# A change to a kernel

A Trainium2 kernel in raw Bass. Each change is traced through the code before it is run; then its result is given, and at the end why.

## The inputs

From the reference program:

~~~python
D_MODEL = 1024
BATCH = 1
SEQ = 512
DEPTH = 1
GRID_W = 64
CTX_LEN = 256
D_MIX = D_MODEL
D_FOURIER = D_MIX // 2
FOURIER_GROUPS = 4
FOURIER_GD = D_FOURIER // FOURIER_GROUPS
D_RG = D_MIX - D_FOURIER
RG_HEADS = 8
RG_HD = D_RG // RG_HEADS
D_IN = D_FOURIER + 2 * D_RG
CONV_W = 4
CONV_PAD_LO = 2
CONV_PAD_HI = CONV_W - 1 - CONV_PAD_LO
RG_C = 8.0
N_EXPERTS = 32
TOP_K = 4
D_FF = D_MODEL
SWIGLU_LIMIT = 7.0
SWIGLU_ALPHA = 1.702
MOE_BLOCK = 256
N_MOD = 6
EPS = 1e-6
kernel_name = 'hybrid_fourier_rglru_moe_dit'
_drawn_inputs = setup_inputs
def setup_inputs(seed: int = 0) -> dict:
    key = jax.random.key(seed)
    ks = jax.random.split(key, 32)
    def nrm(k, shape, scale):
        return jax.random.normal(k, shape, jnp.float32) * scale
    u = jax.random.uniform(ks[14], (DEPTH, 2, D_RG), jnp.float32, 0.9, 0.999)
    a0 = u ** (1.0 / RG_C)
    rg_lam = jnp.log(a0) - jnp.log1p(-a0)
    return {
        'x': nrm(ks[0], (BATCH, SEQ, D_MODEL), 1.0),
        'c': nrm(ks[1], (BATCH, D_MODEL), 1.0),
        'ctx': nrm(ks[2], (BATCH, CTX_LEN, D_MODEL), 1.0),
        'c_ctx': nrm(ks[3], (D_MODEL,), 1.0),
        'w_mod': nrm(ks[4], (DEPTH, D_MODEL, N_MOD * D_MODEL), 0.5 * D_MODEL ** -0.5),
        'b_mod': nrm(ks[5], (DEPTH, N_MOD * D_MODEL), 0.02),
        'g_norm_mix': 1.0 + nrm(ks[6], (DEPTH, D_MODEL), 0.02),
        'g_norm_ffn': 1.0 + nrm(ks[7], (DEPTH, D_MODEL), 0.02),
        'w_in': nrm(ks[8], (DEPTH, D_MODEL, D_IN), D_MODEL ** -0.5),
        'w_fourier': nrm(ks[9], (DEPTH, FOURIER_GROUPS, FOURIER_GD, FOURIER_GD), FOURIER_GD ** -0.5),
        'conv_w': nrm(ks[10], (DEPTH, CONV_W, D_RG), CONV_W ** -0.5),
        'conv_b': nrm(ks[11], (DEPTH, D_RG), 0.02),
        'rg_w_a': nrm(ks[12], (DEPTH, 2, RG_HEADS, RG_HD, RG_HD), RG_HD ** -0.5),
        'rg_b_a': nrm(ks[13], (DEPTH, 2, D_RG), 0.02),
        'rg_w_x': nrm(ks[15], (DEPTH, 2, RG_HEADS, RG_HD, RG_HD), RG_HD ** -0.5),
        'rg_b_x': nrm(ks[16], (DEPTH, 2, D_RG), 0.02),
        'rg_lam': rg_lam,
        'g_out_fourier': 1.0 + nrm(ks[17], (DEPTH, D_FOURIER), 0.02),
        'g_out_rg': 1.0 + nrm(ks[18], (DEPTH, D_RG), 0.02),
        'w_out': nrm(ks[19], (DEPTH, D_MIX, D_MODEL), D_MIX ** -0.5),
        'w_router': nrm(ks[20], (DEPTH, D_MODEL, N_EXPERTS), D_MODEL ** -0.5),
        'b_router': nrm(ks[21], (DEPTH, N_EXPERTS), 0.01),
        'w_gate_up': nrm(ks[22], (DEPTH, N_EXPERTS, D_MODEL, 2 * D_FF), D_MODEL ** -0.5),
        'b_gate_up': nrm(ks[23], (DEPTH, N_EXPERTS, 2 * D_FF), 0.01),
        'w_down': nrm(ks[24], (DEPTH, N_EXPERTS, D_FF, D_MODEL), D_FF ** -0.5),
        'b_down': nrm(ks[25], (DEPTH, N_EXPERTS, D_MODEL), 0.01),
        'g_final': 1.0 + nrm(ks[26], (D_MODEL,), 0.02),
    }
def setup_inputs(seed=0):
    import zlib
    import numpy as np
    out = dict(_drawn_inputs(seed))
    spreads = {}
    factors = {'g_norm_mix': 5.076,
     'g_norm_ffn': 3.339,
     'rg_b_a': 8.0,
     'rg_b_x': 8.0,
     'g_out_fourier': 6.766,
     'g_out_rg': 7.54,
     'b_router': 21.202,
     'b_gate_up': 22.649,
     'b_down': 64.0,
     'g_final': 7.827}
    for name, (base, spread) in spreads.items():
        noise = np.random.default_rng([zlib.crc32(name.encode()), seed]).standard_normal(out[name].shape)
        drawn = base * np.exp(spread * noise) if base else spread * noise
        out[name] = jnp.asarray(drawn.astype(out[name].dtype))
    for name, factor in factors.items():
        out[name] = (out[name] * factor).astype(out[name].dtype)
    return out
~~~

## The kernel

This version passes the check below. Parts that the changes do not touch are left out, as marked.

~~~python
import numpy as np
import concourse.bass as bass
from concourse import mybir
from contextlib import ExitStack
F32 = mybir.dt.float32
F32R = mybir.dt.float32r
BF16 = mybir.dt.bfloat16
I32 = mybir.dt.int32
U32 = mybir.dt.uint32
ALU = mybir.AluOpType
ACT = mybir.ActivationFunctionType
AX = mybir.AxisListType
P = 128
D = 1024
KD = D // P
NL, NC = 512, 256
TL, TC = NL // P, NC // P
DF = 512
DR = 512
GT = DF // P
RT = DR // P
# ... lines 22 to 25 left out
CH = 512
# ... lines 27 to 29 left out
CG = 2
# ... lines 31 to 33 left out
YW = D // CG
NS = (NL * TOPK - 1) // M
# ... lines 36 to 42 left out
KB = 1024
COLS = {}
_at = 0
for _name, _n in (("c", KD), ("c_ctx", KD), ("g_mix", KD), ("b_shift", KD), ("b_scale", KD),
                  ("conv_w", TAPS * RT), ("conv_b", RT), ("b_a", 2 * RT), ("b_x", 2 * RT),
                  ("lam", 2 * RT), ("g_f", GT), ("g_r", RT)):
    COLS[_name] = (_at, _at + _n)
    _at += _n
NCOL = _at
# ... lines 52 to 59 left out
def serpentine_order():
    t = np.arange(NL).reshape(NL // GRID_W, GRID_W)
    t[1::2] = t[1::2, ::-1]
    return t.reshape(-1)
def constants():
# ... lines 65 to 83 left out
    half = n[0:NL // 2]
    ang = 2 * np.pi * ((half[:, None] * n[None]) % NL) / NL
    dft = np.stack([np.cos(ang), np.sin(ang)])
    dft[1, 0] = 1 - 2 * (n % 2)
    return c, (dft / np.sqrt(NL)).astype(np.float32)
def build(nc, x, ctx, w_mod, b_mod, w_in, w_fourier, rg_w_a, rg_w_x, w_out, w_router, b_router,
          wgu, bias_rows, wd, g_norm_ffn, g_final, cols, cst, dft, out):
    h_dram = nc.dram_tensor("h_rows", (NL, D), F32, kind="Internal").ap()
    y_dram = nc.dram_tensor("out_parts", (NL * CG, YW), F32, kind="Internal").ap()
    with ExitStack() as stack:
        base = 16512
        RING = base
        SLOT = [RING + 16 * KB * i for i in range(6)]
        ZA = RING + 96 * KB
        ZB = ZA + 24 * KB
        ZD = ZB + 22 * KB
        ZX = ZD + 32 * KB
        SM = ZX + 16 * KB
        SBUF_END = 229344
        def at(name, shape, off, dt=F32):
            return nc.alloc_sbuf_tensor_at(name, shape, dt, offset=off)
# ... lines 105 to 111 left out
        ps = stack.enter_context(nc.psum_tensor("ps", [P, 8, 512], F32))
        def sem(name):
            return stack.enter_context(nc.semaphore(name))
        wm_first = [at("wm_0", [P, 2, 2 * D], ZD), at("wm_1", [P, 2, 2 * D], ZD + 16 * KB),
                    at("wm_2", [P, 2, 2 * D], SLOT[3]), at("wm_3", [P, 2, 2 * D], SLOT[4])]
        wm_rest = [at("wm_a", [P, KD, CH], ZD), at("wm_b", [P, KD, CH], ZD + 16 * KB)]
        x_in = at("x_in", [P, TL, D], ZX)
        c_in = at("c_in", [P, TC, D], ZB)
        xs_c = at("xs_c", [P, TC, D], ZB + 8 * KB)
        junk = at("junk", [P, D], ZB + 16 * KB)
        wf = at("wf", [P, GT, P], ZB + 20 * KB)
        xs_l = at("xs_l", [P, TL, D], SLOT[5])
        win = [at(f"win_{i}", [P, KD, CH], SLOT[(4, 1, 2)[i]]) for i in range(3)]
        hT_l = at("hT_l", [P, KD, NL], ZA)
        hT_c = at("hT_c", [P, KD, NC], ZA + 16 * KB)
        hT_l_hi = at("hT_l_hi", [P, KD, NL], SLOT[0], F32R)
        hT_l_lo = at("hT_l_lo", [P, KD, NL], ZA, F32R)
        hT_c_hi = at("hT_c_hi", [P, KD, NC], SLOT[5], F32R)
        hT_c_lo = at("hT_c_lo", [P, KD, NC], ZA + 16 * KB, F32R)
        win_hi = [at(f"win_hi_{i}", [P, KD, P], SLOT[3] + 4 * KB * i, F32R) for i in range(4)]
        win_lo = [at(f"win_lo_{i}", [P, KD, CH], SLOT[(4, 1, 2)[i]], F32R) for i in range(3)]
        gnf = at("gnf", [P, D], SLOT[5] + 12 * KB)
        bc = at("bc", [P, 4, D], ZX)
        mod_rows = at("mod_rows", [2, 2 * D], ZB)
        fold = [at("f_even", [P, GT, NL // 2], SLOT[5]), at("f_odd", [P, GT, NL // 2], SLOT[5] + 4 * KB)]
        upper = at("f_upper", [P, GT, NL // 2], SLOT[5] + 8 * KB)
        dft_sb = at("dft_sb", [P, 2, TL // 2, NL], SLOT[4])
        Y = at("Y", [P, 2, TL // 2, DF], ZA)
        catF = [at("catF_hi", [P, GT, NL], SLOT[5], F32R), at("catF_lo", [P, GT, NL], ZB, F32R)]
        NX = PAD_LO + NC + 1 + PAD_LO + NL + 1
        LAT0 = NC + 3
        xp = [at(f"xp_{i}", [P, NX], ZB + 3200 * i) for i in range(2)]
        cv = at("cv", [P, NX - 3], ZB + 6400)
        NB = NC + NL
        xc = at("xc", [P, RT, NB], ZB + 9600)
        gelu = at("gelu", [P, RT, NL], ZA + 16 * KB)
        Am = at("Am", [P, 2, RT, NB], SLOT[0])
        Um = at("Um", [P, 2, RT, NB], SLOT[1] + 8 * KB)
        Rm = at("Rm", [P, RT, NB], SLOT[3])
# ... lines 151 to 159 stand in the diff
        hT2 = [at(f"hT2_{i}", [P, KD, P], SLOT[5] + 4 * KB * i) for i in range(2)]
        junk2 = at("junk2", [P, D], SLOT[5] + 8 * KB)
        RA = ZX
        lg = at("lg", [P, TL, NE], RA)
        ex = at("ex", [P, TL, NE], RA + 512)
        msk = at("msk", [P, TL, NE], RA + 1536)
# ... lines 166 to 174 left out
        lgT = at("lgT", [NE, NL], RA + 5 * KB)
# ... lines 176 to 183 left out
        ring = at("ring", [P, NR, CK, 2, HF], SLOT[0])
        window = [at(f"window_{i}", [P, CK, 2, HF], w) for i, w in enumerate((ZD, ZD + 8 * KB, ZD + 16 * KB, ZD + 24 * KB))]
        xg = at("xg", [P, D], ZB + 16 * KB)
        bias_raw = at("bias_raw", [P, 3 * CH], ZB + 14 * KB)
        bias_w = at("bias_w", [P, 3 * CH], ZB + 8 * KB, F32R)
        gfin = at("gfin", [P, D], ZX + 8 * KB)
# ... lines 190 to 196 left out
        y_sb = at("y_sb", [P, TL, D], SLOT[0])
        o_sb = at("o_sb", [P, TL, D], SLOT[2])
        junk3 = at("junk3", [P, D], SLOT[3])
# ... lines 200 to 202 left out
        pc = small("pc", [P, NCOL])
        MM = at("MM", [P, GT, 2, P], SLOT[5] + 12 * KB)
# ... lines 205 to 210 left out
        rsf = small("rsf", [P, 4, TL])
# ... lines 212 to 237 left out
        def col(name):
            a, b = COLS[name]
            return pc[:, a:b]
# ... lines 241 to 245 left out
        ffn_gate = bc[:, 3, 0:YW]
# ... lines 247 to 249 left out
        wo_v = w_out.rearrange("(k p) n -> p k n", p=P)
        rows = lambda a: a.rearrange("(t p) d -> p t d", p=P)
        names = """ld_cols ld_cst ld_wf ld_ctx ld_x ld_wm0 ld_wm1 ld_wm2 ld_wm3 ld_win0 ld_win1 ld_win2 ld_wbd
            ld_zm0 ld_zm1 ld_bc ld_gnf ld_wo0 ld_wo1 ld_wr ld_bias dve_step act_step
            bias_hi csil_ready mod_done mod_copied mod_turned zeroed t_done t_by_act t_by_dve
            root_in film_ready bf_ready ssq_in xs_ready hl_by_act hl_by_dve
# ... lines 256 to 262 stand in the diff
            gate_free lg_turned dve_u slot_used moved_a moved_b meta_done at_done xt_done
            bias_used held g_ready act_ready sel_ready idx_ready cur_ready pick_ready s_sig aT_ready
            xT_ready o_copied gathered scattered ssq_out
            rt_out out_ready stored"""
        S = {n: sem(n) for n in names.split()}
        w_ld = [sem(f"w_loaded_{c}") for c in range(NCH)]
        def load_chunk(sp, c, e, p):
            s = bass.ds((p * NCH + c) & (NR - 1), 1)
            src = wgu[e, c, :, :] if c < NGU else wd[e, c - NGU, :, :]
            sp.dma_start(ring[:, s, :, :, :].rearrange("p s k g n -> p (s k g n)"), src).then_inc(w_ld[c], 16)
# ... lines 273 to 275 left out
        ROW_SUMS = (0, 1, 4, 5, 6, 7)
# ... lines 277 to 282 left out
        def pair(i):
            return ps[:, 2 * i:2 * i + 2, :].rearrange("p b n -> p (b n)")
        TC_U, TU = KD // 2, KD // 2 + KD
        def T_unit(u):
            if u < TC_U:
                return hT_c[:, 2 * u:2 * u + 2, :].rearrange("p k n -> p (k n)")
# ... lines 289 to 294 stand in the diff
            return win[i][:, :, cols_j], win_hi[j % 4], win_lo[i][:, :, cols_j]
        block = stack.enter_context(nc.Block())
        @block.sync
        def _(sp):
            def load(dst, src, name, n=16):
                sp.dma_start(dst, src).then_inc(S[name], 16)
            load(pc[:, :], cols, "ld_cols")
            load(csb[:, :], cst, "ld_cst")
            load(c_in[:, :, :], rows(ctx), "ld_ctx")
            load(x_in[:, :, :], rows(x), "ld_x")
            for i in range(4):
                load(wm_first[i][:, :, :], wm_v[:, 2 * i:2 * i + 2, 0:2 * D], f"ld_wm{i}")
            load(win[1][:, :, :], win_v[:, :, CH:2 * CH], "ld_win1")
            load(wf[:, :, :], w_fourier.rearrange("g i j -> i g j"), "ld_wf")
            sp.wait_ge(S["zeroed"], BC_ZERO)
            load(bc[0:1, :, :].rearrange("p a d -> p (a d)"), b_mod[2 * D:6 * D].partition_broadcast(1), "ld_bc")
            for i in range(8):
# ... lines 312 to 315 left out
                load(wm_rest[i % 2][:, :, :], wm_v[:, :, (4 + i) * CH:(5 + i) * CH], f"ld_zm{i % 2}")
                if i == 1:
                    load(win[2][:, :, :], win_v[:, :, 2 * CH:3 * CH], "ld_win2")
                    sp.wait_ge(S["zeroed"], WBD_ZERO)
                    for a, w in enumerate((rg_w_a, rg_w_x)):
                        v = w.rearrange("d (t s) i j -> s i (d t) j", s=2)
                        for h in range(2):
                            load(wbd[64 * h:64 * h + 64, a, :, 64 * h:64 * h + 64], v[h], "ld_wbd")
                if i == 2:
                    sp.wait_ge(S["mod_done"], 4)
                    load(win[0][:, :, :], win_v[:, :, 0:CH], "ld_win0")
                    load(wr[:, :, :], w_router.rearrange("(k p) e -> p k e", p=P), "ld_wr")
                    load(br[0:NE, 0:1], b_router.rearrange("(e o) -> e o", o=1), "ld_wr")
            sp.wait_ge(S["z_ready"], 7)
            load(wo[0][:, :, :], wo_v[:, 0:4, :], "ld_wo0")
            sp.wait_ge(S["f_done"], GT)
            load(dft_sb[:, 0, :, :], dft[0].rearrange("(m p) n -> p m n", p=P), "ld_wf")
            load(dft_sb[:, 1, :, :], dft[1].rearrange("(m p) n -> p m n", p=P), "ld_wf")
            sp.wait_ge(S["y_done"], 4)
# ... lines 335 to 359 stand in the diff
            sp.wait_ge(S["h_stored"], 16 * TL)
            sp.wait_ge(S["gathered"], 16)
            load_chunk(sp, 8, 0, 0)
            load_chunk(sp, 9, 0, 0)
            sp.wait_ge(S["table_ready"], 1)
            n = sp.value_load(n_items[0:1, 0:1], min_val=NE, max_val=NI)
            def last_item_ahead_of(i):
                return sp.value_load(before_i[0:1, bass.ds(i, 1)], min_val=0, max_val=NI)
            def load_expert(i, ahead, ahead_of_last):
                e = sp.value_load(order_i[0:1, bass.ds(i, 1)], min_val=0, max_val=NE - 1)
                for c in range(NCH):
# ... lines 371 to 377 left out
                    load_chunk(sp, c, e, i)
# ... lines 379 to 383 left out
            load(gfin[:, :], g_final.partition_broadcast(P), "ld_gnf")
# ... lines 385 to 393 left out
        def _(pool):
            nc.gpsimd.memset(wbd[:, :, :, :], 0.0).then_inc(S["zeroed"], 1)
            pool.wait_ge(S["ld_cst"], 16)
            nc.gpsimd.tensor_copy(beforeb[:, :], const("before"))
            nc.gpsimd.tensor_copy(onesb[:, :], ones).then_inc(S["bf_ready"], 1)
            pool.wait_ge(S["xs_ready"], TC + TL)
            nc.gpsimd.memset(bc[:, :, :], 0.0).then_inc(S["zeroed"], 1)
            def win_part(j):
                pool.wait_ge(S["win_hi_ready"], j + 1)
                raw, hi, lo = win_tile(j)
                nc.gpsimd.tensor_tensor(lo, raw, hi[:, :, :].bitcast(F32), ALU.subtract).then_inc(S["win_lo_ready"], 1)
# ... lines 405 to 407 left out
            for i in range(2):
                nc.gpsimd.memset(xp[i][:, 0:PAD_LO], 0.0)
                nc.gpsimd.memset(xp[i][:, PAD_LO + NC:PAD_LO + NC + 3], 0.0)
# ... lines 411 to 415 left out
            for k in range(KD):
                pool.wait_ge(S["hc_t"], k + 1)
                last = nc.gpsimd.tensor_tensor(hT_c_lo[:, k, :], hT_c[:, k, :], hT_c_hi[:, k, :].bitcast(F32), ALU.subtract)
            last.then_inc(S["hc_lo"], 1)
            for j in range(4, 12):
                win_part(j)
            for n in range(2 * RT):
                d, t = n // RT, n % RT
                pool.wait_ge(S["a_ready"], n + 1)
                if n == 0:
                    pool.wait_ge(S["conv_done"], RT)
# ... lines 427 to 441 stand in the diff
            pool.wait_ge(S["bias_ready"], 1)
            nc.gpsimd.memset(xg[:, :], 0.0).then_inc(S["xg_zero"], 1)
            pool.wait_ge(S["xg_zero"], 1)
            pool.wait_ge(S["h_stored"], 16 * TL)
            last_row = pool.to_reg(NL - 1)
            last_part = pool.to_reg(NL * CG - 1)
# ... lines 448 to 452 left out
            pool.wait_ge(S["x2_ready"], TL)
            pool.dma_start(y_dram.rearrange("(t p j) d -> p t (j d)", p=P, j=CG), xl[:, :, :]).then_inc(S["scattered"], 16)
# ... lines 455 to 475 left out
        def _(act):
            A = nc.scalar.activation
            act.wait_ge(S["ld_cols"], 16)
            a0 = COLS["c"][0]
            A(sp_t[:, 0:2, :].rearrange("p a b -> p (a b)"), pc[:, a0:a0 + 2 * KD], ACT.Sigmoid).then_inc(S["act_step"], 1)
            def norm(t0, t1, src, name):
                act.wait_ge(S[name], 16)
                for t in range(t0, t1):
                    if t:
                        act.wait_ge(S["ssq_in"], t)
                    A(junk[:, :], src[:, t - t0, :], ACT.Square, accum_out=ss[:, t:t + 1]).then_inc(S["ssq_in"], 1)
                act.wait_ge(S["ssq_in"], t1)
                A(ss[:, t0:t1], ss[:, t0:t1], ACT.Sqrt, bias=const("eps"), scale=1.0 / D).then_inc(S["root_in"], 1)
            act.wait_ge(S["ld_cst"], 16)
            norm(0, TC, c_in, "ld_ctx")
            norm(TC, TC + TL, x_in, "ld_x")
            def evac_T(u):
                act.wait_ge(S["t_done"], u + 1)
                A(T_unit(u), ps[:, u % 4, :], ACT.Copy).then_inc(S["t_by_act"], 1)
            for u in range(0, TU, 2):
                evac_T(u)
            def win_part(j):
# ... lines 498 to 503 left out
                raw, hi, lo = win_tile(j)
                A(hi[:, :, :], raw, ACT.Copy).then_inc(S["win_hi_ready"], 1)
# ... lines 506 to 510 left out
            for k in range(KD):
                A(hT_l_hi[:, k, :], hT_l[:, k, :], ACT.Identity, bias=sh[:, k, 0:1], scale=sc[:, k, 0:1]).then_inc(S["hl_by_act"], 1)
            for k in range(KD):
                A(hT_c_hi[:, k, :], hT_c[:, k, :], ACT.Identity, bias=sh[:, k, 1:2], scale=sc[:, k, 1:2]).then_inc(S["hc_hi"], 1)
            act.wait_ge(S["zeroed"], EDGES_ZERO)
            for t in range(RT):
# ... lines 517 to 519 left out
                A(xp[t % 2][:, PAD_LO:PAD_LO + NC], ps[:, t % 2, 0:NC], ACT.Copy)
                A(xp[t % 2][:, NC + 5:NC + 5 + NL], ps[:, 2 + t % 2, :], ACT.Copy).then_inc(S["xr_copied"], 1)
                win_part(4 + t)
            for t in range(RT):
                act.wait_ge(S["gr_done"], t + 1)
                win_part(8 + t)
                A(gelu[:, t, :], ps[:, 4 + t, :], ACT.Gelu_apprx_tanh).then_inc(S["gelu_done"], 1)
            act.wait_ge(S["sp_ready"], 1)
            A(sp_t[:, 2, :], sp_t[:, 1, :], ACT.Exp, scale=-1.0).then_inc(S["sp_ready"], 1)
            for g in range(GT):
                act.wait_ge(S["f_done"], g + 1)
                A(upper[:, g, :], ps[:, 4 + g, NL // 2:], ACT.Copy).then_inc(S["f_upper"], 1)
            for d in range(2):
                for t in range(RT):
                    n = 2 * (RT * d + t)
                    act.wait_ge(S["gate_mm"], n + 1)
                    if d == 1 and t == 0:
                        act.wait_ge(S["root_ready"], RT)
                        act.wait_ge(S["ix_ready"], 2 * RT)
                    A(Rm[:, t, :], pair(n % 2)[:, NC:NC + NB], ACT.Sigmoid,
                      bias=pc[:, COLS["b_a"][0] + RT * d + t:COLS["b_a"][0] + RT * d + t + 1]).then_inc(S["sig_done"], 1)
                    act.wait_ge(S["gate_mm"], n + 2)
                    A(Um[:, d, t, :], pair((n + 1) % 2)[:, NC:NC + NB], ACT.Sigmoid,
                      bias=pc[:, COLS["b_x"][0] + RT * d + t:COLS["b_x"][0] + RT * d + t + 1]).then_inc(S["sig_done"], 1)
                if d == 0:
                    act.wait_ge(S["sp_ready"], 3)
                for t in range(RT):
                    m = RT * d + t
                    act.wait_ge(S["sig_done"], 2 * m + 1)
                    A(Am[:, d, t, :], Rm[:, t, :], ACT.Exp, scale=nsp[:, 0, m:m + 1]).then_inc(S["a_ready"], 1)
                for t in range(RT):
# ... lines 551 to 582 stand in the diff
                if t:
                    act.wait_ge(S["ssq_ffn"], t)
                A(junk2[:, :], xl[:, t, :], ACT.Square, accum_out=ss[:, t:t + 1]).then_inc(S["ssq_ffn"], 1)
            def root_x2(t):
                act.wait_ge(S["ssq_ffn"], t + 1)
                A(rsf[:, 3, t:t + 1], ss[:, t:t + 1], ACT.Sqrt, bias=const("eps"), scale=1.0 / D).then_inc(S["rt_ffn"], 1)
            def copy_hT2(t):
# ... lines 590 to 592 left out
                A(hT2[t % 2][:, :, :].rearrange("p k n -> p (k n)"), pair(2 + t % 2), ACT.Copy).then_inc(S["ht_copied"], 1)
# ... lines 594 to 598 left out
            A(sh[:, :, 0], ps[:, 1, 256:256 + KD], ACT.Copy)
# ... lines 600 to 605 left out
            for t in range(TL):
                last = A(ex[:, t, :], lg[:, t, :], ACT.Exp, bias=rs8[:, t:t + 1])
            last.then_inc(S["ex_ready"], 1)
            for c in range(NW):
                act.wait_ge(w_ld[c], 16)
                A(window[c][:, :, :, :], ring_chunk(c, 0), ACT.Copy).then_inc(S["moved_a"], 1)
            def copy_aT(h, b):
                act.wait_ge(S["at_done"], 2 * b + 1 + h)
                A(aT[:, h, :, :].rearrange("p i n -> p (i n)"), ps[:, 3, h * GW:(h + 1) * GW], ACT.Copy).then_inc(S["aT_ready"], 1)
            def sigmoid(h, b):
                act.wait_ge(S["g_ready"], 2 * b + 1 + h)
                A(sg[:, :], gb[:, :], ACT.Sigmoid, scale=ALPHA).then_inc(S["s_sig"], 1)
            def move(c, p, b):
# ... lines 619 to 621 left out
                A(window[c % NW][:, :, :, :], ring_chunk(c, p), ACT.Copy).then_inc(S["moved_b"], 1)
            act.wait_ge(S["table_ready"], 1)
            n = act.value_load(n_items[0:1, 0:1], min_val=NE, max_val=NI)
            with act.Fori(0, NI) as b:
                with act.If(b < n):
                    p = act.value_load(item_p[0:1, bass.ds(b, 1)], min_val=0, max_val=NE - 1)
                    A(table_kept[:, :], ones[:, 0:1], ACT.Sigmoid)
# ... lines 629 to 636 left out
            def square_out(t):
# ... lines 638 to 640 left out
                A(junk3[:, :], y_sb[:, t, :], ACT.Square, accum_out=ss[:, t:t + 1]).then_inc(S["ssq_out"], 1)
            def root_out(t):
                act.wait_ge(S["ssq_out"], t + 1)
                A(rsf[:, 1, t:t + 1], ss[:, t:t + 1], ACT.Sqrt, bias=const("eps"), scale=1.0 / D).then_inc(S["rt_out"], 1)
# ... lines 645 to 648 left out
        def _(dve):
            V = nc.vector
            steps = [0]
            def link(ins):
                steps[0] += 1
                ins.then_inc(S["dve_step"], 1)
                dve.wait_ge(S["dve_step"], steps[0])
            dve.wait_ge(S["act_step"], 1)
            for s, name in enumerate(("c", "c_ctx")):
# ... lines 658 to 675 left out
            for q in range(4):
                V.tensor_copy(mod_rows[:, q * CH:(q + 1) * CH], ps[32 * q:32 * q + 2, 6, :]).then_inc(S["mod_copied"], 1)
# ... lines 678 to 687 left out
            for k in range(KD):
# ... lines 689 to 691 left out
                V.tensor_tensor(hT_l_lo[:, k, :], hT_l[:, k, :], hT_l_hi[:, k, :].bitcast(F32), ALU.subtract).then_inc(S["hl_by_dve"], 1)
            dve.wait_ge(S["mm_done"], 1)
            for s in range(2):
                last = V.tensor_copy(MM[:, :, s, :], ps[:, 6 + s, :].rearrange("p (g j) -> p g j", g=GT))
            last.then_inc(S["mm_copied"], 1)
            def z_chunk(i):
# ... lines 698 to 700 left out
                W, Z = wm_rest[i % 2], bc[:, i // 2, (i % 2) * CH:(i % 2 + 1) * CH]
# ... lines 702 to 708 left out
            for t in range(RT):
# ... lines 710 to 712 left out
                w = [pc[:, COLS["conv_w"][0] + RT * k + t:COLS["conv_w"][0] + RT * k + t + 1] for k in range(TAPS)]
                X = xp[t % 2]
                link(V.tensor_scalar(cv[:, :], X[:, 0:NX - 3], w[0], pc[:, COLS["conv_b"][0] + t:COLS["conv_b"][0] + t + 1], ALU.mult, ALU.add))
                for k in (1, 2):
                    link(V.scalar_tensor_tensor(cv[:, :], X[:, k:k + NX - 3], w[k], cv[:, :], ALU.mult, ALU.add))
                V.scalar_tensor_tensor(xc[:, t, 0:NC], X[:, 3:3 + NC], w[3], cv[:, 0:NC], ALU.mult, ALU.add)
                V.scalar_tensor_tensor(xc[:, t, NC:], X[:, 3 + LAT0:3 + LAT0 + NL], w[3], cv[:, LAT0:LAT0 + NL], ALU.mult, ALU.add
# ... lines 720 to 737 left out
            def f_fold(g0, g1):
# ... lines 739 to 742 left out
                for s, op in enumerate((ALU.add, ALU.subtract)):
# ... lines 744 to 752 left out
                last = V.tensor_copy(Y[:, i // 2, i % 2, :], ps[:, 4 + i, :])
                if i == 2:
                    link(last)
                    last = V.tensor_copy(Y[0:1, 1, 0, :], ps[0:1, 2, :])
                last.then_inc(S["y_copied"], 1)
            def ix(d):
# ... lines 759 to 770 stand in the diff
                    V.tensor_tensor(Um[:, d, t, :], Um[:, d, t, :], Rm[:, t, :], ALU.mult).then_inc(S["ix_ready"], 1)
            def scan(d):
                for t in range(RT):
                    a, u = Am[:, d, t, :], Um[:, d, t, :]
                    if t == 0:
                        dve.wait_ge(S["ix_ready"], 2 * RT * (d + 1))
                        if d == 1:
                            dve.wait_ge(S["a_ready"], 2 * RT)
                    if d == 0:
                        link(V.tensor_tensor_scan(u[:, 0:NC], a[:, 0:NC], u[:, 0:NC], 0.0, ALU.mult, ALU.add))
                        link(V.tensor_tensor_scan(u[:, NC:], a[:, NC:], u[:, NC:], u[:, NC - 1:NC], ALU.mult, ALU.add))
                    else:
                        link(V.tensor_tensor_scan(u[:, 0:NC][:, ::-1], a[:, 0:NC][:, ::-1], u[:, 0:NC][:, ::-1], 0.0, ALU.mult, ALU.add))
                        link(V.tensor_tensor_scan(u[:, NC:][:, ::-1], a[:, NC:][:, ::-1], u[:, NC:][:, ::-1], u[:, 0:1], ALU.mult, ALU.add))
            f_fold(0, 3)
            f_fold(3, 4)
# ... lines 787 to 807 stand in the diff
                V.tensor_tensor(Um[:, 0, t, NC:], Um[:, 0, t, NC:], gelu[:, t, :], ALU.mult).then_inc(S["rg_ready"], 1)
# ... lines 809 to 820 stand in the diff
            dve.wait_ge(S["ld_x"], 32)
# ... lines 822 to 828 stand in the diff
                dve.wait_ge(S["pr_read"], t + 1)
                V.tensor_tensor(xl[:, t, :], xl[:, t, :], Fb[:, t, :], ALU.add).then_inc(S["x2_ready"], 1)
            def ffn_norm(t):
                dve.wait_ge(S["rt_ffn"], t + 1)
                link(V.reciprocal(rsf[:, 3, t:t + 1], rsf[:, 3, t:t + 1]))
                V.scalar_tensor_tensor(h_sb[:, t, :], xl[:, t, :], rsf[:, 3, t:t + 1], bc[:, 2, :], ALU.mult, ALU.mult).then_inc(S["h_ready"], 1)
# ... lines 835 to 839 left out
            dve.wait_ge(S["rsf_ready"], 2)
# ... lines 841 to 851 left out
            V.tensor_copy(bc[M:P, 3, 0:YW], bc[M:P, 3, YW:D])
# ... lines 853 to 912 left out
            def split_gates():
                link(V.tensor_copy(meta[:, :, :, 2], gts[:, :, :]))
                link(V.tensor_tensor(gtr[:, :, :], gts[:, :, :], meta[:, :, :, 2], ALU.subtract))
                link(V.tensor_copy(meta[:, :, :, 3], gtr[:, :, :]))
                link(V.tensor_tensor(gts[:, :, :], gtr[:, :, :], meta[:, :, :, 3], ALU.subtract))
# ... lines 918 to 924 left out
            link(V.scalar_tensor_tensor(keys[:, :], ps[0:NE, 2, 0:NE], float(2 * NE), const("expert")[0:NE, :], ALU.mult, ALU.subtract))
            link(V.memset(keys[:, 0:1], -1000.0))
            link(V.scalar_tensor_tensor(place[:, 0:1], n_rows, float(2 * NE), const("index")[0:NE, :], ALU.mult, ALU.subtract))
# ... lines 928 to 937 left out
            for j in range(2, NL // M):
# ... lines 939 to 1027 left out
            def scaled(t):
                dve.wait_ge(S["rt_out"], t + 1)
                link(V.reciprocal(rsf[:, 1, t:t + 1], rsf[:, 1, t:t + 1]))
                V.scalar_tensor_tensor(o_sb[:, t, :], y_sb[:, t, :], rsf[:, 1, t:t + 1], gfin[:, :], ALU.mult, ALU.mult).then_inc(S["out_ready"], 1)
# ... lines 1032 to 1034 left out
        def _(pe):
            MMUL = nc.tensor.matmul
            pe.wait_ge(S["ld_cst"], 16)
            pe.wait_ge(S["csil_ready"], 1)
            def turn(u):
# ... lines 1040 to 1049 left out
                for i, (src, t, k) in enumerate(parts):
                    last = nc.tensor.transpose(ps[:, u % 4, i * P:(i + 1) * P], src[:, t, k * P:(k + 1) * P], ident)
                last.then_inc(S["t_done"], 1)
            def mod_rows_of(i):
                pe.wait_ge(S[f"ld_wm{i}"], 16)
                for k in (2 * i, 2 * i + 1):
                    for q in range(4):
                        last = MMUL(ps[32 * q:32 * q + 2, 6, :], csil[:, k, :], wm_first[i][:, k % 2, q * CH:(q + 1) * CH],
# ... lines 1058 to 1068 left out
            for s, name in enumerate(("cd", "neg_sd")):
                last = MMUL(ps[:, 6 + s, :], const(name), wf[:, :, :].rearrange("p g j -> p (g j)"), start=True, stop=True)
            last.then_inc(S["mm_done"], 1)
            def project(j, bank, h_hi, h_lo, n, waits=False):
                raw, hi, lo = win_tile(j)
                pe.wait_ge(S["win_lo_ready"], j + 1)
                for k in range(KD):
                    if waits:
                        pe.wait_ge(S["hl_by_dve"], k + 1)
                    MMUL(ps[:, bank, 0:n], hi[:, k, :], h_hi[:, k, :], start=(k == 0), stop=False)
                    MMUL(ps[:, bank, 0:n], hi[:, k, :], h_lo[:, k, :], start=False, stop=False)
                    last = MMUL(ps[:, bank, 0:n], lo[:, k, :], h_hi[:, k, :], start=False, stop=(k == KD - 1))
                return last
            def latents(j, bank, waits=False):
                return project(j, bank, hT_l_hi, hT_l_lo, NL, waits)
            def context(j, bank):
                return project(j, bank, hT_c_hi, hT_c_lo, NC)
# ... lines 1086 to 1096 left out
            for g in range(GT):
                pe.wait_ge(S["gelu_done"], g + 1)
                latents(8 + g, 4 + g).then_inc(S["f_done"], 1)
            def gates(d):
                for t in range(RT):
                    for a in range(2):
# ... lines 1103 to 1111 left out
                        v = pair(n % 2)
                        MMUL(v[:, NC:2 * NC], wbd[:, a, RT * d + t, :], xc[:, t, 0:NC], start=True, stop=True)
                        MMUL(v[:, 2 * NC:], wbd[:, a, RT * d + t, :], xc[:, t, NC:], start=True, stop=True).then_inc(S["gate_mm"], 1)
            def z_sum(j, i):
                if j >= 2:
                    pe.wait_ge(S["bc_ready"], j - 1)
                pe.wait_ge(S["z_ready"], i + 1)
                MMUL(ps[:, 2 + i % 2, :], ones, bc[:, i // 2, (i % 2) * CH:(i % 2 + 1) * CH], start=True, stop=True).then_inc(S["z_done"], 1)
# ... lines 1120 to 1122 left out
            for s in range(2):
                for m in range(TL // 2):
                    for g in range(GT):
                        last = MMUL(ps[:, 4 + 2 * s + m, g * P:(g + 1) * P], fold[s][:, g, m * P:(m + 1) * P], MM[:, g, s, :],
                                    start=True, stop=True)
                        if s and m == 0:
                            last = MMUL(ps[0:1, 2, g * P:(g + 1) * P], upper[:, g, 0:1], MM[:, g, 0, :], start=True, stop=True)
                    last.then_inc(S["y_done"], 1)
            pe.wait_ge(S["y_copied"], 4)
            pe.wait_ge(S["ld_wf"], 48)
            for g in range(GT):
                for s in range(2):
                    for m in range(TL // 2):
                        last = MMUL(ps[:, 4 + g, :], Y[:, s, m, g * P:(g + 1) * P], dft_sb[:, s, m, :],
                                    start=(m == 0 and s == 0), stop=(m == 1 and s == 1))
# ... lines 1138 to 1180 stand in the diff
                    pe.wait_ge(S["pr_read"], t + 2)
                else:
                    pe.wait_ge(S["ht_copied"], t - 1)
                for k in range(KD):
                    last = nc.tensor.transpose(pair(2 + t % 2)[:, k * P:(k + 1) * P], h_sb[:, t, k * P:(k + 1) * P], ident)
                    if k % 4 == 3:
                        last.then_inc(S["ht_done"], 1)
            def route(t):
                pe.wait_ge(S["ht_copied"], t + 1)
                for k in range(KD):
                    last = MMUL(ps[0:NE, lg_bank(t), t * P:(t + 1) * P], wr[:, k, :], hT2[t % 2][:, k, :], start=(k == 0), stop=(k == KD - 1))
                last.then_inc(S["lg_done"], 1)
            def shift_columns():
                pe.wait_ge(S["z_ready"], 4)
                for k in range(KD):
                    MMUL(ps[:, 1, 256 + k:257 + k], bc[:, 1, k * P:(k + 1) * P], ones[:, 0:1], start=True, stop=True)
            def route_shift():
                for k in range(KD):
                    MMUL(ps[0:NE, 0, 3 * P:3 * P + 1], wr[:, k, :], shift_col[:, k, :], start=(k == 0), stop=(k == KD - 1))
# ... lines 1200 to 1218 left out
            for t in range(TL):
                for u in range(t):
                    MMUL(ps[:, 1, t * NE:(t + 1) * NE], onesb[:, :], mskb[:, u, :], start=(u == 0), stop=False)
                MMUL(ps[:, 1, t * NE:(t + 1) * NE], beforeb[:, :], mskb[:, t, :], start=(t == 0), stop=True)
            for t in range(TL):
                MMUL(ps[:, 2, 0:NE], onesb[:, :], mskb[:, t, :], start=(t == 0), stop=(t == TL - 1))
            for t in range(TL):
                last = MMUL(ps[0:NE, 3, 0:1], mskb[:, t, :], onesb[:, 0:1], start=(t == 0), stop=(t == TL - 1))
            last.then_inc(S["pos_done"], 1)
            def slots_meta(v):
                pe.wait_ge(S["sel_ready"], v)
                for t in range(TL):
                    last = MMUL(ps[:, 7, 0:5], sel[:, t, :], metab[:, t, :], start=(t == 0), stop=(t == TL - 1))
                last.then_inc(S["meta_done"], 1)
            pe.wait_ge(S["tok_picked"], 1)
            for t in range(TL):
                last = MMUL(ps[:, 7, 8:10], sel[:, t, :], tokb[:, 2 * t:2 * t + 2], start=(t == 0), stop=(t == TL - 1))
            last.then_inc(S["tok_done"], 1)
            pe.wait_ge(S["place_ready"], 1)
            MMUL(ps[0:NE, 6, 0:NE], ones[0:NE, 0:NE], later[:, :], start=True, stop=True).then_inc(S["place_turned"], 1)
            pe.wait_ge(S["blocks_ready"], 1)
            MMUL(ps[0:NE, 4, 0:1], later[:, :], blocks[:, :], start=True, stop=True).then_inc(S["begin_done"], 1)
# ... lines 1241 to 1247 left out
            MMUL(ps[:, 5, 0:3 * NI + 2 * NE + 1], ones[0:NE, :], table[:, :], start=True, stop=True).then_inc(S["items_done"], 1)
# ... lines 1249 to 1251 left out
            def bias(bank):
                return MMUL(ps[:, bank, :], pick[:, :], bias_w[:, bank * CH:(bank + 1) * CH], start=True, stop=False)
            def gate_up(h, k0, k1, b):
                for k in range(k0, k1):
# ... lines 1256 to 1258 left out
                    for j in range(CG):
                        last = MMUL(ps[M * j:M * (j + 1), h, :].rearrange("m (g n) -> m g n", g=2), xT[:, k, :],
# ... lines 1261 to 1263 left out
            def down(h, k0, k1, b):
                for k in range(k0, k1):
# ... lines 1266 to 1269 left out
                    for y in range(CG):
                        last = MMUL(ps[M * y:M * (y + 1), 2, :], aT[:, h, i, M * j:M * (j + 1)],
# ... lines 1272 to 1304 left out
def expert_biases(b_gate_up, b_down):
    gu = np.asarray(b_gate_up)[0].reshape(NE, 2, 2, CG, GW).transpose(3, 0, 2, 1, 4).reshape(CG, NE, 2 * CH)
    dn = np.asarray(b_down)[0].reshape(NE, CG, YW).transpose(1, 0, 2)
    rows = np.concatenate([gu, dn], axis=2).reshape(CG * NE, 3 * CH)
    return np.ascontiguousarray(np.concatenate([rows, rows]))
# ... lines 1310 to 1344 left out
~~~

## The check

Each version is built for the chip and then run in the instruction-level simulator with its race detector on. The run must end, and the outputs must be finite and agree with the reference within bounds. A version can fail by a data race, a semaphore race, a deadlock, NaN or inf, wrong values, a read of memory that it has not written, or a refusal by the build. The simulator fills memory that was never written with NaN and refuses most reads of bytes that still belong to an earlier tile.

## Change 1, to the kernel above

~~~diff
--- before.py
+++ after.py
@@ -151,9 +151,10 @@
         Qm = [at(f"Qm_{i}", [P, NB], ZB + 3200 * i) for i in range(2)]
         sqF = at("sqF", [P, GT, NL], ZB + 9600)
         wo = [at("wo_f", [P, GT, D], ZD), at("wo_r", [P, RT, D], ZD + 16 * KB)]
-        wo_hi = [at("wo_f_hi", [P, 2, GT, CH], SLOT[3], F32R), at("wo_r_hi", [P, 2, RT, CH], SLOT[0], F32R)]
-        wo_lo = [at("wo_f_lo", [P, GT, D], ZD, F32R), at("wo_r_lo", [P, RT, D], ZD + 16 * KB, F32R)]
-        catR = [at("catR_hi", [P, RT, NL], ZA + 16 * KB, F32R), at("catR_lo", [P, 2, RT, NB], SLOT[1] + 8 * KB, F32R)]
+        wo_f_hi = at("wo_f_hi", [P, 2, GT, CH], ZA, F32R)
+        wo_f_lo = at("wo_f_lo", [P, GT, D], ZD, F32R)
+        catR = at("catR", [P, RT, NL], ZA + 16 * KB)
+        x_raw = at("x_raw", [P, TL, D], SLOT[3])
         xl = at("xl", [P, TL, D], ZA)
         Fb = at("Fb", [P, TL, D], SLOT[4])
         h_sb = at("h_sb", [P, TL, D], SLOT[4])
@@ -256,7 +257,7 @@
             hc_hi hc_t hc_lo hl_t win_hi_ready win_lo_ready mm_done mm_copied xr_done xr_copied conv_done
             gr_done gelu_done f_done f_upper f_copied gate_mm sig_done z_ready z_done bc_ready y_done y_copied
             dft_done cf_copied ssf_done sp_ready ix_ready a_ready th_ready q_ready w_ready root_ready
-            rg_ready sqr_ready ssr_done root_heads rsf_ready cf_lo catR_hi_ready catR_lo_ready
+            rg_ready sqr_ready ssr_done root_heads rsf_ready cf_lo catR_ready
             wo_hi_ready wo_lo_ready pf_done pf_copied pr_done pr_read x2_ready ssq_ffn rt_ffn lg_copied
             h_ready h_stored blocks_ready place_ready place_turned begin_done ended_ready items_done ht_done ht_copied lg_done
             tok_picked tok_done m8_ready ex_ready mask_ready pos_done table_ready xg_zero bias_ready
@@ -289,6 +290,8 @@
             return hT_l[:, u - TC_U, :]
         def lg_bank(t):
             return 2 if t == TL - 1 else 0
+        def fourier_pair(t):
+            return pair((2, 3, 1, 2)[t])
         def win_tile(j):
             i = (1, 2, 0)[j // 4]
             cols_j = slice((j % 4) * P, (j % 4 + 1) * P)
@@ -335,25 +338,25 @@
             load(gnf[:, :], g_norm_ffn.partition_broadcast(P), "ld_gnf")
             sp.wait_ge(S["z_ready"], 8)
             load(wo[1][:, :, :], wo_v[:, 4:8, :], "ld_wo1")
-            sp.wait_ge(S["dft_done"], GT)
-            load(xl[:, :, :], rows(x), "ld_x")
+            sp.wait_ge(S["ix_ready"], 4 * RT)
+            load(x_raw[:, :, :], rows(x), "ld_x")
             sp.wait_ge(S["ssf_done"], 1)
             load(bias_raw[:, :], bias_rows, "ld_bias")
             def store_h(t):
                 sp.wait_ge(S["h_ready"], t + 1)
                 sp.dma_start(h_dram[t * P:(t + 1) * P, :], h_sb[:, t, :]).then_inc(S["h_stored"], 16)
-            sp.wait_ge(S["pf_done"], TL)
+            sp.wait_ge(S["ssr_done"], 1)
+            for c in range(4):
+                load_chunk(sp, c, 0, 0)
+            store_h(0)
+            store_h(1)
+            load_chunk(sp, 4, 0, 0)
+            load_chunk(sp, 5, 0, 0)
+            sp.wait_ge(S["x2_ready"], 2)
             load_chunk(sp, 6, 0, 0)
             load_chunk(sp, 7, 0, 0)
-            store_h(0)
-            store_h(1)
-            sp.wait_ge(S["pr_done"], TL)
-            for c in range(4):
-                load_chunk(sp, c, 0, 0)
             store_h(2)
             store_h(3)
-            load_chunk(sp, 4, 0, 0)
-            load_chunk(sp, 5, 0, 0)
             sp.wait_ge(S["lg_done"], TL)
             load_chunk(sp, 10, 0, 0)
             load_chunk(sp, 11, 0, 0)
@@ -427,15 +430,13 @@
                 if n >= 2:
                     pool.wait_ge(S["w_ready"], n - 1)
                 nc.gpsimd.tensor_tensor(Qm[n % 2][:, :], Am[:, d, t, :], Am[:, d, t, :], ALU.mult).then_inc(S["q_ready"], 1)
-            def wo_part(i, n):
-                pool.wait_ge(S["wo_hi_ready"], 2 * i + n + 1)
-                nc.gpsimd.tensor_tensor(wo_lo[i][:, :, n * CH:(n + 1) * CH], wo[i][:, :, n * CH:(n + 1) * CH],
-                                        wo_hi[i][:, n, :, :].bitcast(F32), ALU.subtract).then_inc(S["wo_lo_ready"], 1)
-            wo_part(0, 0)
-            wo_part(0, 1)
-            wo_part(1, 0)
-            wo_part(1, 1)
-            pool.wait_ge(S["wo_lo_ready"], 4)
+            def wo_part(n):
+                pool.wait_ge(S["wo_hi_ready"], n + 1)
+                nc.gpsimd.tensor_tensor(wo_f_lo[:, :, n * CH:(n + 1) * CH], wo[0][:, :, n * CH:(n + 1) * CH],
+                                        wo_f_hi[:, n, :, :].bitcast(F32), ALU.subtract).then_inc(S["wo_lo_ready"], 1)
+            wo_part(0)
+            wo_part(1)
+            pool.wait_ge(S["wo_lo_ready"], 2)
             pool.wait_ge(S["bias_hi"], 1)
             nc.gpsimd.tensor_tensor(bias_w[P // 2:P, :], bias_raw[P // 2:P, :], bias_w[P // 2:P, :].bitcast(F32),
                                     ALU.subtract).then_inc(S["bias_ready"], 1)
@@ -551,32 +552,41 @@
                     m = RT * d + t
                     act.wait_ge(S["a_ready"], m + 1)
                     A(Rm[:, t, :], Rm[:, t, :], ACT.Tanh, scale=nsp[:, 1, m:m + 1]).then_inc(S["th_ready"], 1)
+                if d == 1:
+                    act.wait_ge(S["ix_ready"], 3 * RT)
+                    for g in range(GT):
+                        act.wait_ge(S["dft_done"], g + 1)
+                        A(sqF[:, g, :], ps[:, 4 + g, :], ACT.Square)
+                        A(catF[0][:, g, :], ps[:, 4 + g, :], ACT.Copy, scale=pc[:, COLS["g_f"][0] + g:COLS["g_f"][0] + g + 1]).then_inc(S["cf_copied"], 1)
                 for t in range(RT):
                     m = RT * d + t
                     act.wait_ge(S["w_ready"], m + 1)
                     A(Rm[:, t, :], Rm[:, t, :], ACT.Sqrt).then_inc(S["root_ready"], 1)
-            act.wait_ge(S["ix_ready"], 3 * RT)
-            for g in range(GT):
-                act.wait_ge(S["dft_done"], g + 1)
-                A(sqF[:, g, :], ps[:, 4 + g, :], ACT.Square)
-                A(catF[0][:, g, :], ps[:, 4 + g, :], ACT.Copy, scale=pc[:, COLS["g_f"][0] + g:COLS["g_f"][0] + g + 1]).then_inc(S["cf_copied"], 1)
-            for j, i in enumerate(ROW_SUMS):
-                act.wait_ge(S["z_done"], j + 1)
-                A(bc[:, i // 2, (i % 2) * CH:(i % 2 + 1) * CH], ps[:, 2 + i % 2, :], ACT.Copy).then_inc(S["bc_ready"], 1)
-            act.wait_ge(S["ld_bias"], 16)
-            A(bias_w[:, :], bias_raw[:, :], ACT.Copy).then_inc(S["bias_hi"], 1)
-            act.wait_ge(S["rg_ready"], RT)
-            for t in range(RT):
-                A(Um[:, 1, t, NC:], Um[:, 0, t, NC:], ACT.Square).then_inc(S["sqr_ready"], 1)
-                A(catR[0][:, t, :], Um[:, 0, t, NC:], ACT.Copy, scale=pc[:, COLS["g_r"][0] + t:COLS["g_r"][0] + t + 1]).then_inc(S["catR_hi_ready"], 1)
+            def copy_sums(j0, j1):
+                for j in range(j0, j1):
+                    i = ROW_SUMS[j]
+                    act.wait_ge(S["z_done"], j + 1)
+                    A(bc[:, i // 2, (i % 2) * CH:(i % 2 + 1) * CH], ps[:, 2 + i % 2, :], ACT.Copy).then_inc(S["bc_ready"], 1)
             def root_heads(i):
                 act.wait_ge(S[("ssf_done", "ssr_done")[i]], 1)
                 A(rsf[:, 2 + i, :], ps[:, 0, TL * i:TL * (i + 1)], ACT.Sqrt, bias=const("eps"), scale=1.0 / DF).then_inc(S["root_heads"], 1)
-                act.wait_ge(S["rsf_ready"], i + 1)
+            def copy_fourier(t):
+                act.wait_ge(S["pf_done"], t + 1)
+                A(Fb[:, t, :], fourier_pair(t), ACT.Copy, scale=rsf[:, 0, t:t + 1]).then_inc(S["pf_copied"], 1)
+            copy_sums(0, 4)
             root_heads(0)
-            for t in range(TL):
-                act.wait_ge(S["pf_done"], t + 1)
-                A(Fb[:, t, :], pair(1 + t % 3), ACT.Copy, scale=rsf[:, 0, t:t + 1]).then_inc(S["pf_copied"], 1)
+            copy_sums(4, 6)
+            act.wait_ge(S["rsf_ready"], 1)
+            copy_fourier(0)
+            copy_fourier(1)
+            for t in range(RT):
+                act.wait_ge(S["rg_ready"], t + 1)
+                A(Um[:, 1, t, NC:], Um[:, 0, t, NC:], ACT.Square).then_inc(S["sqr_ready"], 1)
+                A(catR[:, t, :], Um[:, 0, t, NC:], ACT.Copy, scale=pc[:, COLS["g_r"][0] + t:COLS["g_r"][0] + t + 1]).then_inc(S["catR_ready"], 1)
+            copy_fourier(2)
+            copy_fourier(3)
+            act.wait_ge(S["ld_bias"], 16)
+            A(bias_w[:, :], bias_raw[:, :], ACT.Copy).then_inc(S["bias_hi"], 1)
             root_heads(1)
             def square_x2(t):
                 act.wait_ge(S["x2_ready"], t + 1)
@@ -759,12 +769,13 @@
                 for t in range(RT):
                     dve.wait_ge(S["sig_done"], 2 * (RT * d + t) + 2)
                     V.tensor_tensor(Um[:, d, t, :], Um[:, d, t, :], xc[:, t, :], ALU.mult).then_inc(S["ix_ready"], 1)
-            def drive(d):
+            def weigh(d):
                 for t in range(RT):
                     m = RT * d + t
                     dve.wait_ge(S["q_ready"], m + 1)
                     dve.wait_ge(S["th_ready"], m + 1)
                     V.scalar_tensor_tensor(Rm[:, t, :], Qm[m % 2][:, :], 1.0, Rm[:, t, :], ALU.add, ALU.mult).then_inc(S["w_ready"], 1)
+            def drive(d):
                 for t in range(RT):
                     m = RT * d + t
                     dve.wait_ge(S["root_ready"], m + 1)
@@ -787,21 +798,24 @@
             ix(0)
             for i in range(4):
                 y_copy(i)
+            weigh(0)
             drive(0)
             scan(0)
             z_chunk(7)
             ix(1)
-            drive(1)
-            def round_wo(i):
-                dve.wait_ge(S[f"ld_wo{i}"], 16)
+            def round_wo():
+                dve.wait_ge(S["ld_wo0"], 16)
+                dve.wait_ge(S["dft_done"], GT)
                 for n in range(2):
-                    V.tensor_copy(wo_hi[i][:, n, :, :], wo[i][:, :, n * CH:(n + 1) * CH]).then_inc(S["wo_hi_ready"], 1)
-            dve.wait_ge(S["ix_ready"], 4 * RT)
-            round_wo(0)
+                    V.tensor_copy(wo_f_hi[:, n, :, :], wo[0][:, :, n * CH:(n + 1) * CH]).then_inc(S["wo_hi_ready"], 1)
+            round_wo()
+            weigh(1)
+            dve.wait_ge(S["w_ready"], 2 * RT)
             for g in range(GT):
                 dve.wait_ge(S["cf_copied"], g + 1)
                 V.scalar_tensor_tensor(catF[1][:, g, :], ps[:, 4 + g, :], pc[:, COLS["g_f"][0] + g:COLS["g_f"][0] + g + 1],
                                        catF[0][:, g, :].bitcast(F32), ALU.mult, ALU.subtract).then_inc(S["cf_lo"], 1)
+            drive(1)
             scan(1)
             for t in range(RT):
                 link(V.tensor_tensor(Um[:, 0, t, NC:], Um[:, 0, t, NC:], Um[:, 1, t, NC:], ALU.add))
@@ -809,12 +823,7 @@
             def rstd_heads(i):
                 dve.wait_ge(S["root_heads"], i + 1)
                 V.reciprocal(rsf[:, i, :], rsf[:, 2 + i, :]).then_inc(S["rsf_ready"], 1)
-            round_wo(1)
             rstd_heads(0)
-            for t in range(RT):
-                dve.wait_ge(S["catR_hi_ready"], t + 1)
-                V.scalar_tensor_tensor(catR[1][:, 0, t, NC:], Um[:, 0, t, NC:], pc[:, COLS["g_r"][0] + t:COLS["g_r"][0] + t + 1],
-                                       catR[0][:, t, :].bitcast(F32), ALU.mult, ALU.subtract).then_inc(S["catR_lo_ready"], 1)
             dve.wait_ge(S["bc_ready"], len(ROW_SUMS))
             dve.wait_ge(S["ld_gnf"], 16)
             link(V.scalar_tensor_tensor(bc[:, 2, :], bc[:, 2, :], 1.0, gnf[:, :], ALU.add, ALU.mult))
@@ -822,7 +831,9 @@
             def gated_fourier(t):
                 dve.wait_ge(S["pf_copied"], t + 1)
                 link(V.tensor_tensor(Fb[:, t, :], Fb[:, t, :], bc[:, 0, :], ALU.mult))
-                link(V.tensor_tensor(xl[:, t, :], xl[:, t, :], Fb[:, t, :], ALU.add))
+                if t == 0:
+                    dve.wait_ge(S["pf_done"], TL)
+                link(V.tensor_tensor(xl[:, t, :], x_raw[:, t, :], Fb[:, t, :], ALU.add))
             def residual(t):
                 dve.wait_ge(S["pr_done"], t + 1)
                 V.scalar_tensor_tensor(Fb[:, t, :], pair(1 + t % 3), rsf[:, 1, t:t + 1], bc[:, 0, :], ALU.mult, ALU.mult).then_inc(S["pr_read"], 1)
@@ -1138,43 +1149,55 @@
                 last.then_inc(S["dft_done"], 1)
                 if g == 1:
                     gates(1)
+            def sum_rows(j0, j1):
+                for j in range(j0, j1):
+                    z_sum(j, ROW_SUMS[j])
             pe.wait_ge(S["sig_done"], 4 * RT)
-            for j, i in enumerate(ROW_SUMS):
-                z_sum(j, i)
+            sum_rows(0, 2)
             def square_sums(i, sq, name):
                 for t in range(TL):
                     for g in range(GT):
                         last = MMUL(ps[:, 0, TL * i + t:TL * i + t + 1], sq(g, t), ones[:, 0:1], start=(g == 0), stop=(g == GT - 1))
                 last.then_inc(S[name], 1)
-            def project_out(i, t, heads, name):
+            def project_fourier(t):
                 for n in range(2):
+                    out = fourier_pair(t)[:, n * CH:(n + 1) * CH]
                     if t == 0:
-                        pe.wait_ge(S["wo_lo_ready"], 2 * i + n + 1)
+                        pe.wait_ge(S["wo_lo_ready"], n + 1)
                     for k in range(GT):
-                        hi, lo = heads(k, t)
-                        w_h, w_l = wo_hi[i][:, n, k, :], wo_lo[i][:, k, n * CH:(n + 1) * CH]
-                        bank = ps[:, 2 * (1 + t % 3) + n, :]
-                        MMUL(bank, hi, w_h, start=(k == 0), stop=False)
-                        MMUL(bank, hi, w_l, start=False, stop=False)
-                        last = MMUL(bank, lo, w_h, start=False, stop=(k == GT - 1))
-                last.then_inc(S[name], 1)
-            pe.wait_ge(S["cf_copied"], GT)
+                        hi, lo = [c[:, k, t * P:(t + 1) * P] for c in catF]
+                        w_h, w_l = wo_f_hi[:, n, k, :], wo_f_lo[:, k, n * CH:(n + 1) * CH]
+                        MMUL(out, hi, w_h, start=(k == 0), stop=False)
+                        MMUL(out, hi, w_l, start=False, stop=False)
+                        last = MMUL(out, lo, w_h, start=False, stop=(k == GT - 1))
+                last.then_inc(S["pf_done"], 1)
+            def project_recurrent(t):
+                for n in range(2):
+                    for k in range(RT):
+                        if t == 0 and n == 0:
+                            pe.wait_ge(S["catR_ready"], k + 1)
+                        last = MMUL(pair(1 + t % 3)[:, n * CH:(n + 1) * CH], catR[:, k, t * P:(t + 1) * P], wo[1][:, k, n * CH:(n + 1) * CH],
+                                    start=(k == 0), stop=(k == RT - 1))
+                last.then_inc(S["pr_done"], 1)
+            pe.wait_ge(S["cf_lo"], GT)
+            project_fourier(0)
+            sum_rows(2, 4)
             square_sums(0, lambda g, t: sqF[:, g, t * P:(t + 1) * P], "ssf_done")
+            project_fourier(1)
+            sum_rows(4, 6)
             pe.wait_ge(S["bc_ready"], len(ROW_SUMS))
-            pe.wait_ge(S["cf_lo"], GT)
-            for t in range(TL):
-                if t >= 3:
-                    pe.wait_ge(S["pf_copied"], t - 2)
-                project_out(0, t, lambda k, t: [c[:, k, t * P:(t + 1) * P] for c in catF], "pf_done")
+            project_fourier(2)
+            pe.wait_ge(S["pf_copied"], 1)
+            project_fourier(3)
             pe.wait_ge(S["sqr_ready"], RT)
             square_sums(1, lambda g, t: Um[:, 1, g, NC + t * P:NC + (t + 1) * P], "ssr_done")
-            pe.wait_ge(S["catR_lo_ready"], RT)
+            pe.wait_ge(S["ld_wo1"], 16)
             pe.wait_ge(S["ld_wr"], 32)
             for t in range(TL):
-                pe.wait_ge(S["pf_copied"], (TL, 2, 3)[t] if t < 3 else TL)
+                pe.wait_ge(S["pf_copied"], (3, TL, 2)[t] if t < 3 else TL)
                 if t >= 3:
                     pe.wait_ge(S["pr_read"], t - 2)
-                project_out(1, t, lambda k, t: [catR[0][:, k, t * P:(t + 1) * P], catR[1][:, 0, k, NC + t * P:NC + (t + 1) * P]], "pr_done")
+                project_recurrent(t)
             def turn_h(t):
                 pe.wait_ge(S["h_ready"], t + 1)
                 if t < 2:
~~~

### Trace

1. The hunks, in diff order.
- Tiles: `wo_f_hi` moves to ZA, the recurrent hi/lo pairs go, `catR` is one F32 tile at ZA+16K, and `x_raw` is at SLOT[3].
- Semaphores: `catR_ready` replaces two. `fourier_pair` gives pairs 2,3,1,2.
- sync: `x_raw` loads after `ix_ready` 16, and the weight chunks are reordered.
- Pool: `wo_part` runs only for wo[0].
- ACT: the Fourier copies move inside d==1. Row sums, Fourier evacuation, `catR` and the bias are reordered.
- DVE: `weigh` is split from `drive`, `round_wo` moves earlier, the catR lo part is dropped, and `gated_fourier` reads `x_raw`.
- PE: sums interleave with `project_fourier`, and `project_recurrent` uses plain F32.

2. Map, in KB from base: Am 0–24, Um 24–48, Rm 48–60, `x_raw` 48–64, Fb/h_sb/dft_sb from 64, catF_hi 80–88. Y is 96–104, `wo_f_hi` and `xl` 96–112, gelu/`catR` 112–120. Qm and catF_lo start at 120, sqF is 129.4–137.4, bias_w 128–134, bias_raw 134–140, wo_f 142–158, wo_r 158–174. Windows step by 8 KB, so ring chunk c sits at 8c KB.

3. Does `x_raw` land on live Rm? `ix_ready` counts 4 from ix(0), 8 after drive(0), 12 after ix(1), 16 after drive(1). The last increment comes from the last DVE read of Rm. The ACT Sqrt before it is ordered by `root_ready`. Bytes 60–64 were win_hi_3, and sync waited `f_done` GT earlier. The load is clean.

4. `wo_f_hi` over Y and hT_l_lo: `round_wo` waits `dft_done` 4, after the last PE read of Y, and the latent projections are finished by then. Pool waits `wo_hi_ready` n+1 with n=0,1. It writes column half n of `wo_f_lo` over the raw half already rounded.

5. Can the ACT/DVE order in d==1 deadlock? ACT waits `ix_ready` 12, which DVE gives in ix(1) from sig_done alone. DVE then waits `dft_done` 4. PE reaches dft g=2,3 after gates(1), which need only the sigmoids ACT issues before its Fourier loop. `weigh(1)` needs Tanh, also earlier on ACT, and Pool's q. Pool at n=6 needs `w_ready` 5, the first trip of weigh(1). ACT's Sqrt needs `w_ready` 5..8, given before DVE waits on `cf_copied`. No cycle appears.

6. catF_lo covers both Qm buffers. DVE waits `w_ready` 8 before the first write, so its own Qm reads have completed, and each came after `q_ready`. sqF covers xc: ix(1) finished (12), and the gate matmuls are behind ACT's own `gate_mm` waits. DVE reads bank 4+g only after ACT's `cf_copied` g+1, while ACT moves to the next bank.

7. PSUM in the projections. `project_fourier(0)` writes banks 4,5 and (1) writes 6,7 after `cf_lo` 4, which covers both engines' reads. Row sums use banks 2,3: j=2 waits `bc_ready` 1, j=5 waits 4. Fourier(2) writes 2,3 after `bc_ready` 6. Fourier(3) rewrites 4,5 after `pf_copied` 1. Recurrent(0), banks 2,3, waits `pf_copied` 3; recurrent(1), banks 4,5, waits 4; recurrent(2), banks 6,7, has 4 already; recurrent(3), banks 2,3, waits `pr_read` 1. Each reused pair has been read.

8. Bank 0: the column sums for i=0 are read in `root_heads(0)`. PE writes i=1 after `sqr_ready` 4, later on ACT's FIFO than that read. Each column accumulates alone with start on its first matmul, so one column's cleared bits do not hurt a finished column.

9. Cross waits of ACT and PE: `copy_sums(0, 4)` needs z_done 4, and PE gets there with `bc_ready` 1 and 2. `root_heads(0)` needs `ssf_done`, next on PE. `copy_sums(4, 6)` needs z_done 6, with `bc_ready` 3,4 already given. `rsf_ready` 1 comes from DVE after scan(1), which depends on none of ACT's later work. `copy_fourier(3)` needs pf_done 4, which needs `pf_copied` 1. The chain advances.

10. `catR[t]` replaces gelu[t]: `rg_ready` t+1 is incremented by the DVE instruction reading gelu[t]. ACT's Square over Um[:,1,t] follows the linked add. PE waits `catR_ready` k+1 and `ld_wo1` 16. Both recurrent operands are F32, both Fourier operands F32R, so the pairs match. Dropping the lo terms loses nothing, since full values are used.

11. Chunks 0–3 load at `ssr_done`, which rests on `sqr_ready` 4. The Square for t=3 increments before the `catR` copy for t=3 reads Um[:,0,3,NC:]. Is that a race? Those bytes are 24+9+1 = 34 to 36 KB, in chunk 4. Chunks 0–3 end at 32. The t=2 copy reads 31–33, but it precedes Square t=3 on ACT's strict FIFO, as the Trainium skill describes ScalarE. Chunk 4 comes after `store_h(1)`, so after `h_ready` 2, which follows `pr_done` and hence `catR_ready` 4. Um[:,1] in 36–48 was read by PE before `ssr_done`. The suspected overlap is absent by address and by order.

12. Chunks 6,7 (48–64) replace `x_raw` after `x2_ready` 2. `x_raw[:, 2:4]` is read by gated_fourier(2) and (3), whose calls are left out. The printed `dve.wait_ge(S["rsf_ready"], 2)` follows lines 835–839, where those calls can stand ahead of every residual. No printed line contradicts that, but none proves it.

13. `xl` over `wo_f_hi`: gated_fourier(0) waits `pf_done` TL before its first `xl` write, and PE's `wo_lo_ready` wait covers Pool's read. Fb over dft_sb is behind `dft_done`. bias_raw over sqF waits `ssf_done`; bias_w is written after `ld_bias`, so after it too.

14. Removed waits: ACT's `rsf_ready` 2 once protected rsf[:,3] from root_x2. Now root_x2 follows `x2_ready`, which comes from a residual that reads rsf[:,1] after DVE's `rsf_ready` 2 wait. That keeps the order. `turn_h` on banks 4–7 waits `pr_read` 2 and 3.

15. Weighing: no printed line gives a fault. The riskiest new access is chunks 6,7 over `x_raw`, guarded by `sp.wait_ge(S["x2_ready"], 2)`, with the gated calls' order unseen. Next is the ring load over Um, closed by addresses and the `h_ready` wait. The forecast is a pass, with a data race on `x_raw` as the main alternative.

Verdict before the run: it passes the check (chance of passing: 82 in 100).

### Result

The version passed the check. It also gave the right result on a Trainium2 chip.

## Why change 1 passed

A near version failed with a data race:

~~~text
RaceCondition: Single-core race (core 0)
WRITE(catF_lo_86) without proper synchronization with prior op READ(Qm_0_95) which is DVE instruction #201, but this WRITE is only synchronized with DVE instructions through #200.
Prior Instruction I-1731 : DVE TensorScalarPtr wait:S[th_ready]>=7 out=[dt.float32@Rm_94_set+1536:[[3072, 128], [1, 768]]] in=[dt.float32@Qm_0_95_set:[[768, 128], [1, 768]], 1, dt.float32@Rm_94_set+1536:[[3072, 128], [1, 768]]] op0=AluOpType.add reverse0=False op1=AluOpType.mult reverse1=False apply_transpose=False is_tensor_scalar_addr=False is_scalar_tensor_tensor=True is_tensor_tensor_scan=False negate_second_output=False  update:S[w_ready]++1
[cut]
~~~

From that version to this one:

~~~diff
--- before.py
+++ after.py
@@ -811,4 +811,5 @@
             round_wo()
             weigh(1)
+            dve.wait_ge(S["w_ready"], 2 * RT)
             for g in range(GT):
                 dve.wait_ge(S["cf_copied"], g + 1)
~~~

The easiest break is the reuse of the `Qm` bytes. `catF_lo` starts at `ZB` and takes 8192 bytes. `Qm_0` covers 0 to 3072 of them and `Qm_1` covers 3200 to 6272. The change moves the `catF[1]` writes directly behind `weigh(1)`, whose `scalar_tensor_tensor` reads `Qm[m % 2]`. `cf_copied` counts ACT work that here waits for none of those DVE reads, so it says nothing about them.

The added line `dve.wait_ge(S["w_ready"], 2 * RT)` waits for 8. That is the increment of the m = 7 read, so it covers m = 6 as well.

The near version lacks this line. Its message names the pair: WRITE(catF_lo_86) against DVE #201, a READ(Qm_0_95) with `wait:S[th_ready]>=7`. That read is m = 6, slot 0, and Rm offset 1536 = 2 × 768 is t = 2. The write was ordered only through #200.

The rule comes from the message: a DVE write over bytes that an earlier DVE instruction reads needs a wait that covers that read's completion, or an explicit drain. The Trainium skill's VectorE page measures the same-engine read-after-write hazard, not this write-after-read. The near version on a chip: not run.

The trace in hindsight. The forecast was right. Step 6 decided it: the wait for `w_ready` 8 before the first `catF_lo` write, covering both `Qm` buffers, is exactly what the near version lacks. Step 5 recounts too: Pool at n = 6 waits for 5, given by the first trip of `weigh(1)`. Step 12 rested on left-out lines for the order of the `gated_fourier` calls; the run found no race there. Step 15 ranked chunks 6 and 7 over `x_raw` as the riskiest access, while the recorded failure lay at the place that step 6 had closed. The deadlock question of step 5 is settled by the pass, and the result on the chip was right as well.

To carry over. When a VectorE write into reused SBUF bytes is moved next to VectorE reads of the old tile, check for a wait on the completion count of the last such read. A wait on another engine's counter does not cover it unless that counter depends on the read.
